# A change to a kernel

A Trainium2 kernel in raw Bass. Each change is traced through the code before it is run; then its result is given, and at the end why.

## The inputs

From the reference program:

~~~python
D_MODEL = 1024
BATCH = 1
SEQ = 256
DEPTH = 2
GDN_HEADS = D_MODEL // 256
GDN_DK = 128
GDN_DV = 128
GDN_CONV = 4
GDN_CHUNK = 64
MOBA_HEADS = D_MODEL // 128
MOBA_DH = 64
MOBA_BLOCK = 256
MOBA_TOPK = 3
MOBA_QCHUNK = 32
ROPE_DIMS = MOBA_DH // 4
ROPE_THETA = 500000.0
GDN_QK_W = GDN_HEADS * GDN_DK
GDN_V_W = GDN_HEADS * GDN_DV
MOBA_W = MOBA_HEADS * MOBA_DH
D_MIX = GDN_V_W + MOBA_W
IN_SPLITS = (GDN_QK_W, GDN_QK_W, GDN_V_W, GDN_HEADS, GDN_HEADS, GDN_V_W, MOBA_W, MOBA_W, MOBA_W)
N_IN = sum(IN_SPLITS)
D_FF = 256 * ((8 * D_MODEL // 3 + 255) // 256)
FFN_CONV = 3
DEEPNORM_ALPHA = (2 * DEPTH) ** 0.25
DEEPNORM_BETA = (8 * DEPTH) ** -0.25
LN_EPS = 1e-5
NORM_EPS = 1e-6
DEPTH_2 = 1
HEAD_DIM = 64
N_DIFF_HEADS = D_MODEL // 2 // (2 * HEAD_DIM)
DIFF_WIDTH = N_DIFF_HEADS * 2 * HEAD_DIM
N_DIL_HEADS = D_MODEL // 2 // HEAD_DIM
DIL_WIDTH = N_DIL_HEADS * HEAD_DIM
MIX_WIDTH = DIFF_WIDTH + DIL_WIDTH
DIL_PATTERNS = ((128, 1), (512, 4), (2048, 16))
def setup_inputs(seed=0):
    out = dict(first_inputs(seed))
    for name, value in second_inputs(seed + 1).items():
        if name != "x":
            out[name + "_2"] = value
    return out
def setup_inputs(seed=0):
    import zlib
    import numpy as np
    out = dict(_drawn_inputs(seed))
    spreads = {}
    factors = {'gdn_norm_g': 5.669,
     'ffn_conv_b': 5.227,
     'norm1_g_2': 2.776,
     'lam_q2_2': 5.885,
     'lam_k2_2': 4.862,
     'subln_g_2': 4.244,
     'norm2_g_2': 3.745,
     'norm_f_g_2': 2.871}
    for name, (base, spread) in spreads.items():
        noise = np.random.default_rng([zlib.crc32(name.encode()), seed]).standard_normal(out[name].shape)
        drawn = base * np.exp(spread * noise) if base else spread * noise
        out[name] = __import__('jax').numpy.asarray(drawn.astype(out[name].dtype))
    for name, factor in factors.items():
        out[name] = (out[name] * factor).astype(out[name].dtype)
    return out
~~~

## The kernel

This version passes the check below. Parts that the changes do not touch are left out, as marked.

~~~python
import numpy as np
from contextlib import ExitStack
import concourse.bass as bass
from concourse import mybir
F32 = mybir.dt.float32
U32 = mybir.dt.uint32
ACT = mybir.ActivationFunctionType
ALU = mybir.AluOpType
AX = mybir.AxisListType
P = 128
S = 256
T = S // P
D = 1024
KT = D // P
# ... lines 15 to 17 left out
CHUNK = 64
FF = 2816
# ... lines 20 to 22 left out
NE, CAP = 16, 32
BUCKETS, BIAS_HEADS = 32, 12
# ... lines 25 to 28 left out
RING = 4
# ... lines 30 to 42 left out
KP = FT // 2
PAIR_AT = [(u, kk, n) for u, n in enumerate(DOWN_PAIRS) for kk in range(n)]
# ... lines 45 to 47 left out
LAST_ORDER = (1, 6, 2, 5, 3, 7, 4)
UNITS_IN_2 = [0, 512, 1024, 1536, 2048, 2560]
GU_RING = 4
# ... lines 51 to 57 stand in the diff
FIRST_PAIR_BANKS = (6, 7)
BLOCK_BANKS = (3, 2)
UP_RING = 3
POOL_PAIRS = 2
UP_PLACE = {1: (0, 0), 2: (0, 1), 6: (0, 2), 5: (0, 3), 3: (1, 0), 7: (1, 1), 4: (1, 2)}
# ... lines 63 to 70 stand in the diff
H2_BANKS = (0, 1, 4, 5)
HID_BANKS, OUT_BANK = (3, 4, 6), (4, 0)
def constants():
    i = np.arange(P)[:, None]
    j = np.arange(P)[None, :]
    same = (i // CHUNK) == (j // CHUNK)
    neg = lambda ok: np.where(ok, 0.0, NEG)
    token, b = i % CHUNK, np.arange(CHUNK)[None, :]
    parts = {
# ... lines 80 to 112 left out
    return np.ascontiguousarray(np.concatenate([np.asarray(a, np.float32) for a in parts.values()], 1)), at
def bias_tables():
    rel = np.arange(-(S - 1), S + 1)
    n = np.abs(rel)
    half, exact = BUCKETS // 2, BUCKETS // 4
# ... lines 118 to 141 left out
def build(nc, a, out, scratch, CAT):
    ctx = ExitStack()
    with ctx:
        free = SBUF_FLOATS
        arena = ctx.enter_context(nc.sbuf_tensor("arena", [P, free], F32))
        banks = ctx.enter_context(nc.psum_tensor("bank", [P, 8 * 512], F32))
        ps = [banks[:, 512 * i:512 * i + 512] for i in range(8)]
        sems = {}
        def sem(name):
            if name not in sems:
                sems[name] = ctx.enter_context(nc.semaphore(name))
            return sems[name]
# ... lines 154 to 158 left out
            def take(self, *dims):
                n = int(np.prod(dims))
                assert self.at + n <= self.hi, (dims, self.at, n, self.hi)
                v = arena[:, self.at:self.at + n]
                self.at += n
                if len(dims) == 2:
                    v = v.rearrange("p (x y) -> p x y", y=dims[1])
                if len(dims) == 3:
                    v = v.rearrange("p (x y z) -> p x y z", y=dims[1], z=dims[2])
                if len(dims) == 4:
                    v = v.rearrange("p (x y z w) -> p x y z w", y=dims[1], z=dims[2], w=dims[3])
                return v
# ... lines 171 to 174 left out
        ident, ones = table("ident"), table("ones")
# ... lines 176 to 178 left out
        mixT = keep.take(KT, S)
# ... lines 180 to 183 left out
        neg_max, exp_sum, inv_sum = keep.take(4, 2), keep.take(4, 2), keep.take(4, 2)
        ring_at = keep.at
        ring = keep.take(RING, SLOT)
# ... lines 187 to 194 stand in the diff
            return v if n is None else v.rearrange("p (k n) -> p k n", n=n)
        layer_scratch = Region(after_ring, free)
        ln_g, ln_b = layer_scratch.take(D), layer_scratch.take(D)
# ... lines 198 to 242 left out
        def down_blocks(i):
            u, kk, n = PAIR_AT[i]
            wt = slot(U_DOWN + u, 1024)
            weights = wt[:, kk, 0:512], wt[:, kk, 512:], wt[:, n + kk, 0:512], wt[:, n + kk, 512:]
            rows = hidT[:, i, 0:P], hidT[:, i, P:S], hidT[:, KP + i, 0:P], hidT[:, KP + i, P:S]
            return (weights, rows) + tuple([y[:, k, :] for k in range(3)] for y in (hidden_sums[i % SUM_RING], weight_sums[i % SUM_RING]))
        second_scratch = Region(after_experts_ring, free)
        gain = second_scratch.take(D)
        c_tiny = second_scratch.take(320)
        bias_dil = Region(second_scratch.at, free).take(2 * H, 3 * P)
        normed_rows = second_scratch.take(T, D)
        out_quarters = second_scratch.take(D // 4)
        after_quarters = second_scratch.take(2 * H * 3 * P - T * D - D // 4)
        gate_up_extra = second_scratch.take(2, FF)
# ... lines 257 to 268 left out
        expert_gate = mix_flat[:, 0:HALF]
        ahead_gate = expert_gate, const[:, CAT["cum"][0]:CAT["cum"][0] + HALF]
        expert_x = xT.rearrange("p x y -> p (x y)")[:, 0:KT * CAP].rearrange("p (k s) -> p k s", s=CAP)
        placing = xT.rearrange("p x y -> p (x y)")[:, 256:512]
        hidden_t = xT.rearrange("p x y -> p (x y)")[:, 512:512 + (HT + 1) * 64].rearrange("p (k s) -> p k s", s=64)
        hidden_flat = xT.rearrange("p x y -> p (x y)")[:, 512:1024]
        ahead_up = {(0, 0): hidden_flat, (0, 1): after_extra, (2, 0): after_quarters[:, 0:384], (2, 1): after_quarters[:, 384:768]}
# ... lines 276 to 281 stand in the diff
            v = c_tiny[:, second_tiny_at[0]:second_tiny_at[0] + n]
            second_tiny_at[0] += n
            assert second_tiny_at[0] <= 320
            return v if len(dims) == 1 else v.rearrange("p (x y) -> p x y", y=dims[1])
        router_w = second_tiny(KT, NE)
        router_gain = second_tiny(KT)
        sum_sq, inv_rms = second_tiny(T), second_tiny(T)
# ... lines 289 to 292 left out
        router, rmax, rsum = second_tiny(T, NE + 1), second_tiny(T), second_tiny(T)
        slots, chosen_pair, places = second_tiny(T, NE + 1), second_tiny(T, 2), second_tiny(2)
# ... lines 295 to 300 left out
        def _(sp):
            sp.sem_inc(sem("rows_used"), ROW_UNITS)
# ... lines 303 to 314 left out
            def stream(l, u, halves, before=None):
                name, value = before or (used(l, u - RING) if u >= RING else used(l - 1, UNITS + u - RING))
                sp.wait_ge(sem(name), value)
                for to_, from_ in halves:
                    sp.dma_start(to_, from_).then_inc(sem(f"slot_in{u % RING}"), 16)
# ... lines 320 to 323 left out
            def rows(w, l, k0, n, u):
# ... lines 325 to 330 left out
            for l in range(DEPTH):
                name, value = used(l - 1, UNITS - RING)
                sp.wait_ge(sem(name), value)
                def first_blocks(lo, hi):
                    return sp.dma_start(slot(0)[:, lo * D:hi * D], a["first_in"][l, :, lo * D:hi * D])
                if l == 0:
                    first_blocks(0, 1).then_inc(sem("first_columns"), 16)
                    sp.dma_start(xT[:, 4:8, :], a["x_t"][:, 4:8, :]).then_inc(sem("xT_in1"), 16)
# ... lines 339 to 342 left out
                for u in (2, 1) + tuple(range(3, len(UNITS_IN))):
                    name = UNITS_IN[u]
                    stream(l, u, columns(a["w_in"], l, OFF[name], AB_COLUMNS if name == "ab" else 512, u))
                    if u == RING - 1:
                        if l:
                            sp.wait_ge(sem("x_rows"), at(l, "x_rows", 2))
                        sp.dma_start(conv_w, a["conv_columns"][l]).then_inc(sem("conv_in"), 16)
                        for i in range(2):
                            for to_, name_ in ((dt_bias, "gdn_dt_bias"), (a_log, "gdn_a_log")):
                                sp.dma_start(to_[CHUNK * i:CHUNK * i + CHUNK, :], a[name_][bass.ds(l, 1), i, :].broadcast_to([CHUNK, PAIRS])).then_inc(sem("small_in"), 16)
                        sp.dma_start(norm_gain, a["gdn_norm_g"][bass.ds(l, 1), :].rearrange("o p -> p o")).then_inc(sem("small_in"), 16)
                        sp.dma_start(ln_g, bcast(a["ln1_g"], l, D)).then_inc(sem("ln1_in"), 16)
                        sp.dma_start(ln_b, bcast(a["ln1_b"], l, D)).then_inc(sem("ln1_in"), 16)
                        if l == 0:
                            for t in range(T):
                                sp.dma_start(x[:, t, :], a["x"][0, t * P:(t + 1) * P, :]).then_inc(sem("x_in"), 16)
                for i in range(2):
                    stream(l, U_OUT + i, rows(a["w_out"], l, 4 * i, 4, U_OUT + i))
                for i in range(11):
# ... lines 362 to 366 left out
                    if i == RING - 1:
                        sp.wait_ge(sem("x_rows"), at(l, "x_rows", 4))
                        sp.dma_start(ln_g, bcast(a["ln2_g"], l, D)).then_inc(sem("ln2_in"), 16)
                        sp.dma_start(ln_b, bcast(a["ln2_b"], l, D)).then_inc(sem("ln2_in"), 16)
                k0 = 0
                for i, n in enumerate(DOWN_PAIRS):
                    s = slot(U_DOWN + i, 1024)
                    low, high = (a["w_down"][bass.ds(l, 1), k * P:(k + n) * P, :].rearrange("o (k p) n -> p (o k) n", p=P) for k in (k0, KP + k0))
                    stream(l, U_DOWN + i, [(s[:, 0:n], low), (s[:, n:2 * n], high)])
                    k0 += n
            for u, c in enumerate(UNITS_IN_2):
                stream(DEPTH, u, columns(a["w_in_2"], 0, c, 512, u), ("projected_2", 2 * (u - RING + 1)) if u >= RING else None)
# ... lines 379 to 405 stand in the diff
            gate_ahead(1)
            up_ahead(0, 1)
# ... lines 408 to 418 stand in the diff
            sp.wait_ge(sem("logits"), T)
            up_ahead(0, 0)
            def stream_gate_up(e, ks, ahead=0):
                for k in ks:
                    sp.wait_ge(sem("gate_up_free"), e * KT + (ahead * KT + k + 1))
                    gate_up(e, k, (k + GU_RING - 1) % GU_RING, ahead)
            def stream_down(e, ks, ahead=0):
                for k in ks:
                    sp.wait_ge(sem("down_free"), e * DOWNS + (ahead * DOWNS + k + 1))
                    down(e, k, ahead)
            for k in range(GU_RING + 1, KT):
                sp.wait_ge(sem("gate_up_free"), k)
                if k > EXTRA + 1:
# ... lines 432 to 445 stand in the diff
            with sp.Fori(1, NE - 2) as e:
                stream_gate_up(e, range(1, KT), 1)
                stream_down(e, range(D_RING), 1)
# ... lines 449 to 455 stand in the diff
                    sp.wait_ge(sem("final_rows"), 2 * t + h + 1)
                    sp.dma_start(out[0, t * P:(t + 1) * P, cs], x[:, t, cs]).then_inc(sem("stored"), 16)
            sp.wait_ge(sem("stored"), 32 * T)
        @block.gpsimd
        def _(pool):
            pool.dma_start(bucket_table[0:BUCKETS + 1, :], a["bias_table"]).then_inc(sem("bias_in"), 16)
            pool.dma_start(bucket_bias[0:BUCKETS, :], a["rel_bias_2"]).then_inc(sem("bias_in"), 16)
# ... lines 463 to 465 left out
            def up_sums(l, j):
                u = U_UP + j // 2
                r, first = u % RING, 16 if u % RING == 0 else 0
                pool.wait_ge(sem(f"slot_in{r}"), l * (UNITS // RING * 32 - first) + 32 * (u // RING + 1) - first)
# ... lines 470 to 481 left out
            def down_sums(l, i):
                u = U_DOWN + PAIR_AT[i][0]
                r, first = u % RING, 16 if u % RING == 0 else 0
                pool.wait_ge(sem(f"slot_in{r}"), l * (UNITS // RING * 32 - first) + 32 * (u // RING + 1) - first)
# ... lines 486 to 516 left out
            pool.dma_start(gain, a["norm1_g_2"].broadcast_to([P, D])).then_inc(sem("gain_in"), 16)
# ... lines 518 to 522 left out
            pool.dma_start(subln_gain, a["subln_g_2"].broadcast_to([P, P])).then_inc(sem("second_small_in"), 16)
            for n, name in enumerate(("lam_q1_2", "lam_k1_2", "lam_q2_2", "lam_k2_2")):
                pool.dma_start(lambda_vectors[:, n, :], a[name].broadcast_to([P, DH])).then_inc(sem("second_small_in"), 16)
            pool.dma_start(router_w, a["w_router_2"][0].rearrange("(k p) e -> p k e", p=P)).then_inc(sem("second_small_in"), 16)
# ... lines 527 to 532 left out
            pool.dma_start(gain, a["norm2_g_2"].broadcast_to([P, D])).then_inc(sem("gain_in"), 16)
            pool.wait_ge(sem("h2_rows"), T)
            pool.dma_start(gain, a["norm_f_g_2"].broadcast_to([P, D])).then_inc(sem("gain_in"), 16)
# ... lines 536 to 550 left out
        def out_read(l, pairs, pi):
            kind = pairs[pi][0]
            done = sum(1 for k_, _ in pairs[:pi + 1] if k_ == kind)
            return (sem("diff_read"), done) if kind == "diff" else (sem("attended_read"), at(l, "attended_read", done))
        @block.tensor
        def _(pe):
# ... lines 557 to 573 left out
            def channels(u, j0, bank, t=None, step=1, half=None):
                w = slot(u, 512)
                lo, n = (0, S) if t is None else (t * P, P)
# ... lines 577 to 581 left out
            def tokens(u, t, bank, half=None):
                w = slot(u, 512)
                for k in range(KT) if half is None else range(KT // 2 * half, KT // 2 * (half + 1)):
                    last = mm(ps[bank][:, :], xT[:, k, t * P:(t + 1) * P], w[:, k, :], start=(k == 0), stop=(k == KT - 1))
                return last
# ... lines 587 to 647 left out
            def attention(l, pairs, at_step={}, after_step={}):
                n = 2 * len(pairs)
                for i in range(n + 4):
                    if i < n:
                        kind, pr = pairs[i // 2]
                        q, k, _, E, PT = attention_operands(kind)
                        banks, before = score_banks(kind, i), i - (2 if kind == "causal" else 1)
# ... lines 655 to 663 left out
                    if 2 <= i < n + 2:
                        b = i - 2
                        kind, pr = pairs[b // 2]
                        E = attention_operands(kind)[3]
# ... lines 668 to 675 left out
                    if i >= 5 and i % 2 == 1:
                        pi = (i - 5) // 2
                        kind, pr = pairs[pi]
                        _, _, v, _, PT = attention_operands(kind)
# ... lines 680 to 698 left out
            def first_channels(j0, bank, t=None):
                w = slot(0).rearrange("p (j k n) -> p j k n", k=KT, n=P)
                lo, n = (0, S) if t is None else (t * P, P)
# ... lines 702 to 726 left out
            for l in range(DEPTH):
# ... lines 728 to 809 left out
                def blocks(t):
# ... lines 811 to 911 left out
                def mix_half(n):
                    m, half = n // 2, n % 2
# ... lines 914 to 1039 left out
            def diff_mix_half(q):
                m, half = q // 2, q % 2
# ... lines 1042 to 1096 left out
            for t in range(T):
                pe.wait_ge(sem("affinities"), t + 1)
                tr(ps[6 + t][0:NE, t * P:(t + 1) * P], router[:, t, 0:NE], ident).then_inc(sem("affinities_transposed"), 1)
            keep_clock(4)
            def token_columns(tokens, ready, bank, done):
# ... lines 1102 to 1104 left out
                last.then_inc(sem(done), 1)
# ... lines 1106 to 1109 left out
            def rows_gathered(done):
                for t in range(T):
                    pe.wait_ge(sem("one_hot"), T * done - T + t + 1)
# ... lines 1113 to 1115 left out
                pe.wait_ge(sem("pair_ready"), done)
# ... lines 1117 to 1119 left out
            def gathered_transposed(done):
                pe.wait_ge(sem("gathered_copied"), done)
                for h in range(2):
                    last = tr(ps[7][:, 256 + h * P:256 + (h + 1) * P], gathered[:, h * P:(h + 1) * P], ident)
                last.then_inc(sem("gathered_transposed"), 1)
            pe.wait_ge(sem("h2_rows"), T)
            rows_gathered(1)
# ... lines 1127 to 1148 stand in the diff
                        for q in range(4):
                            c = (q % 2) * HALF + c0
                            w = weights[:, q // 2, c:c + n]
                            if first and k == EXTRA + 1 and q < 2:
                                w = ahead_gate[q][:, c0:c0 + n]
                            elif first and k == EXTRA + 1 and b != 1:
                                w = ahead_up[b, q % 2]
                            last = mm(ps[b][32 * q:32 * q + 32, 0:n], expert_x[:, k, :], w, start=(k == 0), stop=(k == KT - 1))
                    last.then_inc(sem("gate_up_free"), 1)
                for b, (c0, n) in enumerate(PIECES):
                    pe.wait_ge(sem("expert_hidden"), e * 3 + b + 1)
# ... lines 1160 to 1192 stand in the diff
            def copy_x1T(l, n):
                act.wait_ge(sem("x1_transposed"), at(l, "x1_transposed", 2 * n + 2))
                f(xT[:, 4:8, P:2 * P], ps[7][:, :].rearrange("p (x y) -> p x y", y=P), ACT.Copy).then_inc(sem("x1_copied"), 1)
            def attention(l, pairs, at_step={}, first_in_step={}):
                n = 2 * len(pairs)
                for i in range(n + 5):
                    if i in first_in_step:
                        first_in_step[i]()
                    if i < n:
                        E = attention_operands(pairs[i // 2][0])[3]
# ... lines 1203 to 1209 left out
                    if 2 <= i < n + 2:
                        b = i - 2
                        kind, pr = pairs[b // 2]
                        PT = attention_operands(kind)[4]
# ... lines 1214 to 1228 left out
            for l in range(DEPTH):
# ... lines 1230 to 1238 left out
                def silu(i):
                    act.wait_ge(sem("convolved"), at(l, "convolved", i + 1))
                    v = qkv[:, CONV_CHANNELS[i]:CONV_CHANNELS[i] + 2, :]
                    if i in (2, 3):
                        to_ = v
                    else:
                        by_block = (key_blocks if i < 2 else value_blocks).rearrange("p (c g) i b -> p g i c b", g=PAIRS)
                        to_, v = by_block[:, i % 2], v.rearrange("p i (c b) -> p i c b", b=CHUNK)
                    f(to_, v, ACT.Silu).then_inc(sem("channels_silu"), 1)
                def read(i, dst, func=ACT.Copy):
                    act.wait_ge(sem("projected"), at(l, "projected", i + 1))
                    f(dst, ps[DENSE[i][2]][:, :], func).then_inc(sem("projection_read"), 1)
                def pair_of(y, i):
                    return y[:, 2 * (i % 2):2 * (i % 2) + 2, :].rearrange("p x y -> p (x y)")
                def scaled_rows(dst, scale, bank, half, done):
# ... lines 1254 to 1256 left out
                    last.then_inc(sem(done), 1)
# ... lines 1258 to 1287 left out
                f(q_squares, qkv[:, 0:4, :], ACT.Square).then_inc(sem("squares"), 1)
# ... lines 1289 to 1304 left out
                for half in range(2):
                    act.wait_ge(sem("kv_rows"), at(l, "kv_rows", 3 + half))
# ... lines 1307 to 1366 left out
                if l == DEPTH - 1:
                    act.wait_ge(sem("x_rows"), at(l, "x_rows", 5))
                    f(mix_flat[:, 0:D], x[:, 0, :], ACT.Square, accum_out=sum_sq[:, 0:1])
                    act.drain()
                    f(inv_rms[:, 0:1], sum_sq[:, 0:1], ACT.Sqrt, scale=1.0 / D, bias=norm_eps).then_inc(sem("first_rms_root"), 1)
                layer_norm_root(1, 1)
            L = DEPTH
            def rms(n, t):
                if n == 0:
                    act.wait_ge(sem("x_rows"), at(L, "x_rows", t + 1))
# ... lines 1377 to 1384 stand in the diff
                act.drain()
                f(inv_rms[:, t:t + 1], sum_sq[:, t:t + 1], ACT.Sqrt, scale=1.0 / D, bias=norm_eps).then_inc(sem("rms_root"), 1 if n else 2)
            rms(0, 1)
            copy_x1T(L, 0)
            def copy_projected(n):
                u, i = n // 2, n % 2
                dst = (qaT, kaT, va, qdT, kdT, vd)[u]
# ... lines 1392 to 1409 left out
            attention(L, SECOND_PAIRS, {i: lambda n=n: copy_projected(n) for i, n in SECOND_READS.items()}
                      | {i: lambda pi=pi: diff_squares(pi) for pi, i in enumerate((8, 9, 11))} | {13: diff_roots, 16: lambda: diff_mixed(1)},
                      {15: lambda: diff_mixed(0)})
            def copy_gathered(done):
                act.wait_ge(sem("rows_gathered"), done)
                f(gathered, ps[7][:, 0:256], ACT.Copy).then_inc(sem("gathered_copied"), 1)
            for t in range(T):
                rms(1, t)
            for t in range(T):
# ... lines 1419 to 1425 stand in the diff
                for b, (c0, n) in enumerate(PIECES):
# ... lines 1427 to 1435 stand in the diff
        @block.vector
        def _(v):
            w = nc.vector
            def attention(l, pairs, at_step={}):
                n = 2 * len(pairs)
                for i in range(n + 5):
# ... lines 1442 to 1458 left out
                    if 1 <= i <= n:
                        b = i - 1
                        kind, pr = pairs[b // 2]
                        E = attention_operands(kind)[3]
# ... lines 1463 to 1465 left out
                        if kind == "diff":
# ... lines 1467 to 1470 left out
                            w.scalar_tensor_tensor(E[:, b % 4, 0, :], E[:, b % 4, 0, :], inv_sum[:, b % 4, 0:1], E[:, b % 4, 1, :], ALU.mult, ALU.add).then_inc(sem("probs"), 1)
# ... lines 1472 to 1566 left out
            for l in range(DEPTH):
# ... lines 1568 to 1637 left out
                def half(y, t):
# ... lines 1639 to 1717 left out
                w.scalar_tensor_tensor(out_arg, out_sq, 1.0 / DK, query_eps, ALU.mult, ALU.add).then_inc(sem("output_args"), 1)
# ... lines 1719 to 1725 left out
                def partial(m):
                    v.wait_ge(sem("mix_partial"), at(l, "mix_partial", m + 1))
                    xs = x[:, m // 2, (m % 2) * 512:(m % 2 + 1) * 512]
                    w.scalar_tensor_tensor(xs, xs, ALPHA, ps[m % 2][:, :], ALU.mult, ALU.add).then_inc(sem("partial_added"), 1)
# ... lines 1730 to 1736 left out
                def down_sums(i):
                    u, kk, n = PAIR_AT[i]
                    if kk == 0:
                        r, k = (U_DOWN + u) % RING, (U_DOWN + u) // RING
                        first = 16 if r == 0 else 0
                        v.wait_ge(sem(f"slot_in{r}"), l * (UNITS // RING * 32 - first) + 32 * (k + 1) - first)
# ... lines 1743 to 1768 left out
                def up_summed(j):
                    pair = FIRST_PAIR_BANKS if j == AHEAD else PAIR_BANKS[j % 2]
                    v.wait_ge(sem("up_product"), at(l, "up_product", j + 1))
                    to_ = ps[BLOCK_BANKS[j % 2]].rearrange("p (x y) -> p x y", y=P)
                    first, even, odd_, third = (up_blocks[:, n:n + 1, :] for n in range(4))
# ... lines 1774 to 1782 left out
                    w.tensor_tensor(to_[:, 2:3, :], third, block(pair, 4), ALU.subtract).then_inc(sem("up_summed"), 1)
# ... lines 1784 to 1809 left out
            def rms(n, t, dst, done):
                if n and t == 0:
                    v.wait_ge(sem("gain_in"), 16 * (n + 1))
# ... lines 1813 to 1822 stand in the diff
            v.wait_ge(sem("second_small_in"), 112)
            w.tensor_mul(router_w, router_w, router_gain.unsqueeze(2).broadcast_to([P, KT, NE]))
            w.memset(slots[:, :, NE:NE + 1], 0.0)
            w.memset(router[:, :, NE:NE + 1], 0.0)
            w.tensor_copy(chosen_pair[:, :, 0], table("tok_col"))
            for n in range(2):
                w.tensor_mul(lambda_vectors[:, 2 * n, :], lambda_vectors[:, 2 * n, :], lambda_vectors[:, 2 * n + 1, :])
            w.tensor_scalar(subln_gain, subln_gain, 1.0 - LAMBDA_INIT, None, ALU.mult)
# ... lines 1831 to 1871 left out
            def router_bias(t):
# ... lines 1873 to 1875 left out
                w.tensor_mul(rmax[:, t:t + 1], rmax[:, t:t + 1], inv_rms[:, t:t + 1]).then_inc(sem("router_bias"), 1)
            def affinities(t):
# ... lines 1878 to 1880 left out
                w.tensor_scalar(router[:, t, 0:NE], router[:, t, 0:NE], rsum[:, t:t + 1], None, ALU.mult).then_inc(sem("affinities"), 1)
# ... lines 1882 to 1907 left out
            def one_hot_rows(e):
                for t in range(T):
                    w.tensor_scalar(one_hot[:, t, :], table("slot"), slots[:, t, bass.ds(e, 1)], None, ALU.is_equal).then_inc(sem("one_hot"), 1)
            def tokens(done):
                v.wait_ge(sem("places_found"), done)
                w.tensor_copy(places, ps[2][:, 400:402])
                v.wait_ge(sem("gathered_transposed"), done)
                w.tensor_copy(expert_x.rearrange("p (q h) s -> p h q s", h=2), ps[7][:, 256:512].rearrange("p (h q s) -> p h q s", q=4, s=CAP)).then_inc(sem("expert_tokens"), 1)
            def placing_ready():
                v.drain()
                w.tensor_scalar(placing, table("tok_row"), places[:, 0:1], places[:, 1:2], ALU.is_equal, ALU.mult).then_inc(sem("placing_ready"), 1)
            one_hot_rows(0)
            w.tensor_copy(chosen_pair[:, :, 1:2], router[:, :, 0:1]).then_inc(sem("pair_ready"), 1)
# ... lines 1921 to 1956 stand in the diff
    nc = bacc.Bacc("TRN2", target_bir_lowering=False, num_devices=1)
    consts, cat = constants()
# ... lines 1959 to 1964 stand in the diff
    arrays["first_in"] = np.ascontiguousarray(first.transpose(0, 2, 3, 1, 4).reshape(DEPTH, P, 4 * D))
    taps = [np.asarray(inputs[name]).reshape(DEPTH, -1, P) for name in ("gdn_conv_w", "ffn_conv_w", "ffn_conv_b")]
    arrays["conv_columns"] = np.ascontiguousarray(np.concatenate(taps, 1).transpose(0, 2, 1))
    for name in _INS:
        v = np.ascontiguousarray(inputs[name])
        if name in ("gdn_dt_bias", "gdn_a_log"):
            v = np.ascontiguousarray(v.reshape(DEPTH, PAIRS, 2).transpose(0, 2, 1))
        arrays[name] = v.reshape(1, -1) if v.ndim == 1 else v
# ... lines 1973 to 1978 left out
~~~

## The check

Each version is built for the chip and then run in the instruction-level simulator with its race detector on. The run must end, and the outputs must be finite and agree with the reference within bounds. A version can fail by a data race, a semaphore race, a deadlock, NaN or inf, wrong values, a read of memory that it has not written, or a refusal by the build. The simulator fills memory that was never written with NaN and refuses most reads of bytes that still belong to an earlier tile. The race detector takes semaphore waits and drains, with what follows from them, as order. Queue order serves between TensorE's matmuls and transposes, except in the row-tile case below; on another engine it does not order a compute instruction's write after an earlier compute instruction's read, whatever the distance. It also counts as data races, when nothing orders them, two engines on one PSUM bank and 32-partition quadrant, reads included; two matmuls from different row tiles of one tiling mode into one bank and quadrant; and two Pool instructions in which different Q7 cores both read or both write the same 16 partitions, the cores being counted from each operand's start partition. A wait on an engine's compute instruction covers its earlier compute instructions. Most reads of SBUF or PSUM bytes last written under another tensor's name are refused, padding included.

## Change 1, to the kernel above

~~~diff
--- before.py
+++ after.py
@@ -51,7 +51,12 @@
 HALF = FF // 2
 HT = HALF // P
 PIECES = [(0, 512), (512, 512), (1024, 384)]
-DOWN_CHUNKS = [(1024, 3), (0, 2), (256, 2), (512, 2), (768, 2)]
+DOWN_CHUNKS = [(0, 4), (512, 4), (1024, 3)]
+SPLIT = 1
+LAST_ROWS = [(0, 0, 4), (1, 0, 4), (2, 0, 2), (2, 2, 1)]
+LAST_SLOT = (3, 0, 1)
+LAST_X = (((0, 0), (0, 2), (0, 3)), ((1, 0), (1, 1)), ((1, 2),), ((1, 3),))
+LAST_SIGNAL = [(3, 512), (0, 528), (1, 528), (4, 32)]
 D_RING, DOWNS = len(DOWN_CHUNKS), 2 * len(DOWN_CHUNKS)
 UP_BANKS = (0, 1, 4)
 PAIR_BANKS = {0: (4, 5), 1: (0, 1)}
@@ -63,8 +68,6 @@
 SECOND_BANKS = (0, 1, 4, 5, 4, 5, 4, 5, 4, 5, 4, 5)
 SECOND_FILL = {**{i: range(3 * i, 3 * i + 3) for i in range(8)}, 8: (24,), 9: (25,), 10: (26, 27), 11: (28, 29), 12: (30, 31)}
 SECOND_READS = {1: 4, 2: 5, 3: 6, 5: 7, 6: 8, 7: 9, 10: 10, 12: 11}
-FIRST_ORDER = (1, 2, 0, 3, 4)
-FIRST_LAST = max(DOWNS // 2 + FIRST_ORDER.index(b) for b in range(3)) + 1
 AHEAD = 3
 EXTRA = GU_RING
 ROWS_BANKS = (2, 3, 6, 7)
@@ -187,8 +190,7 @@
         after_ring = keep.at
         gate_up_ring = Region(ring_at, free).take(GU_RING, 2, FF)
         down_region = Region(ring_at + GU_RING * 2 * FF, free)
-        down_ring = [down_region.take(r, D) for _, r in DOWN_CHUNKS[1:] + DOWN_CHUNKS[:1]]
-        down_ring = down_ring[-1:] + down_ring[:-1]
+        down_ring = [down_region.take(r, D) for _, r in DOWN_CHUNKS]
         after_experts_ring = down_region.at
         def slot(u, n=None):
             v = ring[:, u % RING, :]
@@ -276,6 +278,8 @@
         hidden = xT.rearrange("p x y -> p (x y)")[:, 1280:1280 + 6 * P].rearrange("p (m n) -> p m n", n=P)
         gathered = mix_flat[:, HALF:HALF + 256]
         one_hot = mix_flat[:, HALF + 256:HALF + 512].rearrange("p (t n) -> p t n", n=P)
+        final_rows_at = [banks[:, 512 * b:512 * b + 2048].rearrange("p (q n) -> p q n", q=4)[:, :, 256:512] for b in OUT_BANK]
+        last_down = [gate_up_ring[:, s_].rearrange("p g n -> p (g n)")[:, 0:r * D].rearrange("p (r n) -> p r n", n=D) for s_, (_, r) in zip(LAST_SLOT, DOWN_CHUNKS)]
         second_tiny_at = [0]
         def second_tiny(*dims):
             n = int(np.prod(dims))
@@ -379,27 +383,30 @@
             sp.sem_inc(sem("gate_up_free"), GU_RING)
             sp.sem_inc(sem("down_free"), D_RING)
             def gate_up(e, k, slot_, ahead=0):
-                to_ = gate_up_extra if slot_ == EXTRA else gate_up_ring[:, slot_]
-                for n, w in enumerate(("w_gate_2", "w_up_2")):
-                    sp.dma_start(to_[:, n, :], a[w][0, ahead:][bass.ds(e, 1), k * P:(k + 1) * P, :].rearrange("o p n -> (o p) n")
-                                 ).then_inc(sem(f"gu_in{slot_}"), 16)
+                to_ = (gate_up_extra if slot_ == EXTRA else gate_up_ring[:, slot_]).rearrange("p g n -> p (g n)")
+                sp.dma_start(to_, a["gate_up"][ahead:][bass.ds(e, 1), k * P:(k + 1) * P, :].rearrange("o p n -> (o p) n")
+                             ).then_inc(sem(f"gu_in{slot_}"), 16)
             def down(e, j, ahead=0):
                 b = j % D_RING
                 c0, r = DOWN_CHUNKS[b]
                 lo = j // D_RING * HALF + c0
                 sp.dma_start(down_ring[b].rearrange("p r n -> p (r n)"), a["w_down_2"][0, ahead:][bass.ds(e, 1), lo:lo + r * P, :].rearrange("o (p r) n -> (o p) (r n)", p=P)
                              ).then_inc(sem(f"d_in{b}"), 16)
+            def first_down_rows(r0):
+                c0, r = DOWN_CHUNKS[SPLIT]
+                rows_ = a["w_down_2"][0, 0, c0:c0 + r * P, :].rearrange("(p r) n -> p r n", r=r)
+                sp.dma_start(down_ring[SPLIT][:, r0:r0 + 2, :], rows_[:, r0:r0 + 2, :]).then_inc(sem(f"d_in{SPLIT}"), 16)
             def gate_ahead(half):
-                sp.dma_start(ahead_gate[half], a["w_gate_2"][0, 0, (EXTRA + 1) * P:(EXTRA + 2) * P, half * HALF:half * HALF + HALF]).then_inc(sem("gate_ahead_in"), 16)
+                sp.dma_start(ahead_gate[half], a["gate_up"][0, (EXTRA + 1) * P:(EXTRA + 2) * P, half * HALF:half * HALF + HALF]).then_inc(sem("gate_ahead_in"), 16)
             def up_ahead(b, half):
                 c0, n = PIECES[b]
-                lo = half * HALF + c0
-                sp.dma_start(ahead_up[b, half], a["w_up_2"][0, 0, (EXTRA + 1) * P:(EXTRA + 2) * P, lo:lo + n]).then_inc(sem("gate_ahead_in"), 16)
+                lo = FF + half * HALF + c0
+                sp.dma_start(ahead_up[b, half], a["gate_up"][0, (EXTRA + 1) * P:(EXTRA + 2) * P, lo:lo + n]).then_inc(sem("gate_ahead_in"), 16)
             gate_up(0, 4, EXTRA)
             for i in range(2):
                 stream(DEPTH, 6 + i, rows(a["w_out_2"], 0, 4 * i, 4, 6 + i), ("projected_2", 2 * (3 + i)))
-            for k in (0, D_RING - 1):
-                down(0, k)
+            down(0, D_RING - 1)
+            first_down_rows(2)
             sp.wait_ge(sem("projected_2"), 12)
             gate_up(0, 0, 0)
             sp.wait_ge(sem("scores_biased"), at(DEPTH, "scores_biased", 2 * H))
@@ -408,11 +415,10 @@
             sp.wait_ge(sem("attended"), at(DEPTH, "attended", 8))
             gate_up(0, 1, 1)
             gate_up(0, 3, 3)
-            down(0, 1)
+            down(0, 0)
             sp.wait_ge(sem("rows_used"), (DEPTH + 1) * ROW_UNITS + 2)
             gate_up(0, 2, 2)
-            for k in range(2, D_RING - 1):
-                down(0, k)
+            first_down_rows(0)
             gate_ahead(0)
             up_ahead(2, 0)
             up_ahead(2, 1)
@@ -432,14 +438,11 @@
                     gate_up(0, k, (k - 1) % GU_RING)
                     continue
                 c0, n = PIECES[1]
-                w_ = a["w_up_2"][0, 0, k * P:(k + 1) * P, :].rearrange("p (h n) -> p h n", n=HALF)[:, :, c0:c0 + n]
-                sp.dma_start(gate_up_ring[:, 0, 1, :].rearrange("p (h n) -> p h n", n=HALF)[:, :, c0:c0 + n], w_).then_inc(sem("gu_in0"), 32)
-            stream_gate_up(1, range(0, 2))
-            for i, b in enumerate(FIRST_ORDER):
-                sp.wait_ge(sem("down_free"), D_RING + i + 1)
-                down(0, D_RING + b)
-            stream_gate_up(1, range(2, KT))
-            sp.wait_ge(sem("down_free"), D_RING + FIRST_LAST)
+                w_ = a["gate_up"][0, k * P:(k + 1) * P, FF:].rearrange("p (h n) -> p h n", n=HALF)[:, :, c0:c0 + n]
+                sp.dma_start(gate_up_ring[:, 0, 1, :].rearrange("p (h n) -> p h n", n=HALF)[:, :, c0:c0 + n], w_).then_inc(sem("gu_in0"), 16)
+            stream_gate_up(1, range(0, 3))
+            stream_down(0, range(D_RING, DOWNS))
+            stream_gate_up(1, range(3, KT))
             stream_down(1, range(D_RING))
             stream_gate_up(2, range(1))
             stream_down(1, range(D_RING, DOWNS))
@@ -449,7 +452,14 @@
                 stream_gate_up(e, range(1), 2)
                 stream_down(e, range(D_RING, DOWNS), 1)
             stream_gate_up(NE - 1, range(1, KT))
-            stream_down(NE - 1, range(DOWNS))
+            stream_down(NE - 1, range(D_RING))
+            for i, (b, r0, n) in enumerate(LAST_ROWS):
+                if r0 == 0:
+                    sp.wait_ge(sem("gate_up_free"), GU_RING + (NE - 1) * KT + KT // 2 + b + 1)
+                c0, r = DOWN_CHUNKS[b]
+                lo = HALF + c0
+                rows_ = a["w_down_2"][0, NE - 1, lo:lo + r * P, :].rearrange("(p r) n -> p r n", r=r)
+                sp.dma_start(last_down[b][:, r0:r0 + n, :], rows_[:, r0:r0 + n, :]).then_inc(sem(f"gu_in{LAST_SIGNAL[i][0]}"), 16)
             for t in range(T):
                 for h in range(2):
                     cs = slice(h * 512, (h + 1) * 512)
@@ -1127,22 +1137,31 @@
             gathered_transposed(1)
             def keep_clock_on_rows():
                 mm(ps[1][:, :], ident, normed_rows[:, 0, 0:512], start=True, stop=True)
-            def expert(e, first=False):
+            def down_rows(b, half, weights, r0, n, last):
+                c0 = DOWN_CHUNKS[b][0] // P
+                for r in range(r0, r0 + n):
+                    for q in range(4):
+                        done = mm(ps[5][32 * q:32 * q + 32, 0:256], hidden_t[:, c0 + r, 32 * half:32 * half + 32], weights[:, r, 256 * q:256 * q + 256],
+                                  start=(half == 0 and b == 0 and r == 0), stop=(last and r == r0 + n - 1))
+                return done
+            def rows_of_x(t, q):
+                mm(ps[OUT_BANK[t] + q][:, 256:512], ident, x[:, t, 256 * q:256 * q + 256], start=True, stop=False)
+            def expert(e, first=False, last_one=False):
                 pe.wait_ge(sem("expert_tokens"), e + 1)
                 if not first:
                     pe.wait_ge(sem("expert_added"), e * T)
                 for k in range(KT):
                     if first and k == EXTRA:
                         s_, weights = EXTRA, gate_up_extra
-                        pe.wait_ge(sem(f"gu_in{EXTRA}"), 32)
+                        pe.wait_ge(sem(f"gu_in{EXTRA}"), 16)
                     elif first:
                         n = k if k < EXTRA else k - 1
                         s_, weights = n % GU_RING, gate_up_ring[:, n % GU_RING]
-                        pe.wait_ge(sem(f"gu_in{s_}"), 32 * (n // GU_RING + 1))
+                        pe.wait_ge(sem(f"gu_in{s_}"), 16 * (n // GU_RING + 1))
                     else:
                         n = k + GU_RING - 1
                         s_, weights = n % GU_RING, gate_up_ring[:, n % GU_RING]
-                        pe.wait_ge(sem(f"gu_in{s_}"), e * (KT // GU_RING * 32) + 32 * (n // GU_RING))
+                        pe.wait_ge(sem(f"gu_in{s_}"), e * (KT // GU_RING * 16) + 16 * (n // GU_RING))
                     if first and k == EXTRA + 1:
                         pe.wait_ge(sem("gate_ahead_in"), 6 * 16)
                     for b, (c0, n) in enumerate(PIECES):
@@ -1160,33 +1179,39 @@
                     for m in (2 * b, 2 * b + 1):
                         last = tr(ps[HID_BANKS[b]][:, (m % 2) * P:(m % 2 + 1) * P], hidden[:, m, :], ident)
                     last.then_inc(sem("expert_hidden_transposed"), 1)
-                for j in range(DOWNS):
-                    half, b = j // D_RING, FIRST_ORDER[j % D_RING] if first else j % D_RING
-                    c0, n = DOWN_CHUNKS[b]
+                for j in range(D_RING if last_one else DOWNS):
+                    half, b = j // D_RING, j % D_RING
                     if half == 0:
-                        pe.wait_ge(sem("expert_hidden_copied"), e * 3 + c0 // 512 + 1)
-                    if j > D_RING + 1:
+                        pe.wait_ge(sem("expert_hidden_copied"), e * 3 + b + 1)
+                    if j > D_RING:
                         keep_clock_on_rows()
-                    pe.wait_ge(sem(f"d_in{b}"), e * 32 + 16 * (half + 1))
-                    for r in range(n):
-                        for q in range(4):
-                            last = mm(ps[5][32 * q:32 * q + 32, 0:256], hidden_t[:, c0 // P + r, 32 * half:32 * half + 32], down_ring[b][:, r, 256 * q:256 * q + 256],
-                                      start=(j == 0 and r == 0), stop=(j == DOWNS - 1 and r == n - 1))
-                    last.then_inc(sem("down_free"), 1)
-                    if j == D_RING - 1:
+                        keep_clock_on_rows()
+                    pe.wait_ge(sem(f"d_in{b}"), e * 32 + 16 * (half + 1) + (16 if b == SPLIT else 0))
+                    down_rows(b, half, down_ring[b], 0, DOWN_CHUNKS[b][1], j == DOWNS - 1).then_inc(sem("down_free"), 1)
+                    if j == D_RING - 1 and not last_one:
                         rows_gathered(e + 2)
                     if j == D_RING:
                         gathered_transposed(e + 2)
+                if last_one:
+                    for i, (b, r0, n) in enumerate(LAST_ROWS):
+                        for t, q in LAST_X[i]:
+                            rows_of_x(t, q)
+                        pe.wait_ge(sem(f"gu_in{LAST_SIGNAL[i][0]}"), LAST_SIGNAL[i][1])
+                        last = down_rows(b, 1, last_down[b], r0, n, i == len(LAST_ROWS) - 1)
+                    last.then_inc(sem("down_free"), D_RING)
+                    rows_of_x(0, 1)
                 pe.wait_ge(sem("placing_ready"), e + 1)
                 pe.wait_ge(sem("expert_out"), 2 * e + 2)
                 for t in range(T):
                     for q in range(4):
                         rows = slice(32 * q, 32 * q + 32)
-                        last = mm(ps[OUT_BANK[t] + q][:, 0:256], placing[rows, t * P:(t + 1) * P], out_quarters[rows, :], start=True, stop=True)
+                        to_ = ps[OUT_BANK[t] + q][:, 256:512] if last_one else ps[OUT_BANK[t] + q][:, 0:256]
+                        last = mm(to_, placing[rows, t * P:(t + 1) * P], out_quarters[rows, :], start=not last_one, stop=True)
                     last.then_inc(sem("expert_placed"), 1)
             expert(0, True)
-            with pe.Fori(1, NE) as e:
+            with pe.Fori(1, NE - 1) as e:
                 expert(e)
+            expert(NE - 1, last_one=True)
         @block.scalar
         def _(act):
             f = nc.scalar.activation
@@ -1377,8 +1402,11 @@
                 elif n == 1:
                     act.wait_ge(sem("second_rows"), t + 1)
                 else:
-                    act.wait_ge(sem("expert_added"), NE * T - T + t + 1)
-                f(normed_rows[:, t, :], x[:, t, :], ACT.Square, accum_out=sum_sq[:, t:t + 1])
+                    act.wait_ge(sem("expert_placed"), NE * T - T + t + 1)
+                if n == 2:
+                    f(normed_rows[:, t, :].rearrange("p (q n) -> p q n", q=4), final_rows_at[t], ACT.Square, accum_out=sum_sq[:, t:t + 1])
+                else:
+                    f(normed_rows[:, t, :], x[:, t, :], ACT.Square, accum_out=sum_sq[:, t:t + 1])
                 if n == 1:
                     act.wait_ge(sem("h2_transposed"), 2 * t + 1)
                     f(xT[:, 0:4, t * P:(t + 1) * P], ps[H2_BANKS[2 * t]][:, :].rearrange("p (x y) -> p x y", y=P), ACT.Copy).then_inc(sem("h2_copied"), 1)
@@ -1419,7 +1447,7 @@
                 act.wait_ge(sem("router_bias"), t + 1)
                 f(router[:, t, 0:NE], ps[2 + t][:, 0:NE], ACT.Exp, scale=inv_rms[:, t:t + 1], bias=rmax[:, t:t + 1], accum_out=rsum[:, t:t + 1]).then_inc(sem("router_exps"), 1)
             copy_gathered(1)
-            with act.Fori(0, NE) as e:
+            def expert(e, last_one=False):
                 for b, (c0, n) in enumerate(PIECES):
                     act.wait_ge(sem("gate_up_free"), GU_RING + e * KT + KT)
                     f(expert_gate[0:64, c0:c0 + n], ps[b][0:64, 0:n], ACT.Silu).then_inc(sem("expert_silu"), 1)
@@ -1427,9 +1455,13 @@
                     act.wait_ge(sem("expert_hidden_transposed"), e * 3 + b + 1)
                     last = f(hidden_t[:, 4 * b:4 * b + 4, :], ps[HID_BANKS[b]][:, 0:S].rearrange("p (x y) -> p x y", y=64), ACT.Copy)
                     last.then_inc(sem("expert_hidden_copied"), 1)
-                copy_gathered(e + 2)
+                if not last_one:
+                    copy_gathered(e + 2)
                 act.wait_ge(sem("down_free"), e * DOWNS + DOWNS + D_RING)
                 f(out_quarters[0:64, :], ps[5][0:64, 0:256], ACT.Copy).then_inc(sem("expert_out"), 1)
+            with act.Fori(0, NE - 1) as e:
+                expert(e)
+            expert(NE - 1, last_one=True)
             f(root_table, ln_eps, ACT.Sqrt)
             for t in range(T):
                 rms(2, t)
@@ -1813,10 +1845,13 @@
                 v.wait_ge(sem("rms_root"), 2 * n + t + 1)
                 w.reciprocal(inv_rms[:, t:t + 1], inv_rms[:, t:t + 1])
                 v.drain()
-                parts = 2 if n == 2 else 1
-                for h in range(parts):
-                    cs = slice(h * D // parts, (h + 1) * D // parts)
-                    w.scalar_tensor_tensor(dst[:, t, cs], x[:, t, cs], inv_rms[:, t:t + 1], gain[:, cs], ALU.mult, ALU.mult).then_inc(sem(done), 1)
+                if n < 2:
+                    w.scalar_tensor_tensor(dst[:, t, :], x[:, t, :], inv_rms[:, t:t + 1], gain, ALU.mult, ALU.mult).then_inc(sem(done), 1)
+                    return
+                for h in range(2):
+                    cs = slice(h * 512, h * 512 + 512)
+                    to_, gain_ = (y.rearrange("p (q n) -> p q n", q=2) for y in (dst[:, t, cs], gain[:, cs]))
+                    w.scalar_tensor_tensor(to_, final_rows_at[t][:, 2 * h:2 * h + 2, :], inv_rms[:, t:t + 1], gain_, ALU.mult, ALU.mult).then_inc(sem(done), 1)
             L = DEPTH
             rms(0, 1, normed_rows, "h1_rows")
             copy_x1T(L, 0)
@@ -1921,36 +1956,38 @@
             tokens(1)
             w.memset(hidden[64:P, 5, :], 0.0)
             v.drain()
-            def expert(e):
-                one_hot_rows(e + 1)
-                w.tensor_copy(chosen_pair[:, :, 1:2], router[:, :, bass.ds(e + 1, 1)]).then_inc(sem("pair_ready"), 1)
+            def expert(e, last_one=False):
+                if not last_one:
+                    one_hot_rows(e + 1)
+                    w.tensor_copy(chosen_pair[:, :, 1:2], router[:, :, bass.ds(e + 1, 1)]).then_inc(sem("pair_ready"), 1)
                 placing_ready()
                 for b, (c0, n) in enumerate(PIECES):
                     v.wait_ge(sem("expert_silu"), e * 3 + b + 1)
                     for odd in range(2):
                         m = 2 if odd == 0 or b < 2 else 1
-                        if b < 2:
-                            blocks = lambda y: y.rearrange("p (s n r) -> p r s n", n=P, r=2)[:, odd, :, :]
-                        else:
-                            blocks = lambda y: y.rearrange("p (n r) -> p r n", r=3)[:, odd::2, :]
+                        blocks = lambda y: y.rearrange("p (n r) -> p r n", n=P)[:, odd::2, :]
                         last = w.tensor_mul(hidden[64 * odd:64 * odd + 64, 2 * b:2 * b + m, :], blocks(expert_gate[0:64, c0:c0 + n]), blocks(ps[b][64:P, 0:n]))
                     last.then_inc(sem("expert_hidden"), 1)
-                tokens(e + 2)
+                if not last_one:
+                    tokens(e + 2)
                 v.wait_ge(sem("down_free"), e * DOWNS + DOWNS + D_RING)
                 w.tensor_copy(out_quarters[64:P, :], ps[5][64:P, 0:256]).then_inc(sem("expert_out"), 1)
+                if last_one:
+                    return
                 for t in range(T):
                     v.wait_ge(sem("expert_placed"), e * T + t + 1)
                     xs = x[:, t, :].rearrange("p (q n) -> p q n", q=4)
                     w.tensor_add(xs, xs, banks[:, 512 * OUT_BANK[t]:512 * OUT_BANK[t] + 2048].rearrange("p (q n) -> p q n", q=4)[:, :, 0:256]).then_inc(sem("expert_added"), 1)
                 v.drain()
-            with v.Fori(0, NE) as e:
+            with v.Fori(0, NE - 1) as e:
                 expert(e)
+            expert(NE - 1, last_one=True)
             for t in range(T):
                 rms(2, t, x, "final_rows")
 _INS = ["x", "w_in", "gdn_a_log", "gdn_dt_bias", "gdn_norm_g", "w_out", "ln1_g", "ln1_b", "w_up",
         "w_down", "ln2_g", "ln2_b", "norm1_g_2", "w_in_2", "lam_q1_2", "lam_k1_2",
-        "lam_q2_2", "lam_k2_2", "subln_g_2", "w_out_2", "rel_bias_2", "norm2_g_2", "w_router_2", "w_gate_2",
-        "w_up_2", "w_down_2", "norm_f_g_2"]
+        "lam_q2_2", "lam_k2_2", "subln_g_2", "w_out_2", "rel_bias_2", "norm2_g_2", "w_router_2",
+        "w_down_2", "norm_f_g_2"]
 def kernel(**inputs):
     import concourse.bacc as bacc
     from concourse.bass_utils import run_bass_kernel_spmd
@@ -1959,6 +1996,7 @@
     table, takes = bias_tables()
     arrays = {"consts": consts, "bias_table": table, "takes": takes}
     arrays["norm2_columns"] = np.ascontiguousarray(np.asarray(inputs["norm2_g_2"]).reshape(KT, P).T)
+    arrays["gate_up"] = np.concatenate([np.asarray(inputs["w_gate_2"])[0], np.asarray(inputs["w_up_2"])[0]], 2)
     rows = np.asarray(inputs["x"])[0]
     arrays["x_t"] = np.ascontiguousarray(rows.T.reshape(KT, P, S).transpose(1, 0, 2))
     first = np.asarray(inputs["w_in"])[:, :, OFF["k"]:OFF["k"] + 512].reshape(DEPTH, KT, P, 4, P)
~~~

### Trace

1. Hunks in order.
- Constants: `DOWN_CHUNKS` becomes 4, 4, 3 rows, so `D_RING`=3 and `DOWNS`=6; new `SPLIT`, `LAST_*`; `FIRST_ORDER` goes.
- `down_ring` in chunk order, still 11·D floats.
- New views `final_rows_at` (PSUM columns 256:512, banks 4-7 and 0-3) and `last_down` (gate-up slots 3, 0, 1).
- SP: one DMA per `gate_up` (16, not 32), `first_down_rows`, new stream order, `LAST_ROWS` DMAs on `gu_in3/0/1/4`.
- PE: `down_rows`, `rows_of_x`, peeled last expert, new thresholds.
- ACT and DVE: peeled last expert, final `rms` from PSUM, `blocks` with r=4.
- Host: concatenated `gate_up` array.

2. Do the early down loads hit live ring slots? The down region starts 4·2·2816=22528 floats after `ring_at`. The old physical order was 2,2,2,2,3 rows; before `projected_2` 12 it loaded index 0 (rows 8-10) and index 4 (rows 6-7). After `attended` it loaded rows 0-1, after `rows_used` rows 2-5. The new code first loads chunk 2 (rows 8-10) and `first_down_rows(2)` (rows 6-7). After `attended`, `down(0, 0)` writes rows 0-3, and after `rows_used` rows 4-5. Rows 2-3 (floats 24576 to 26624) therefore move ahead of `sp.wait_ge(sem("rows_used"), ...)`.

3. What occupies those floats? `SLOT` is left out. `last_down` and units of KT·512=4096 suggest a small slot, but `down_blocks` uses 2n rows of 1024, and `after_experts_ring` is separate from `after_ring`. The gate-up waits give hints. Slot 0 (0 to 5632) needs only `projected_2` 12. Slots 1 (5632 to 11264) and 3 (16896 to 22528) need `attended`, and slot 2 (11264 to 16896) needs `rows_used`. Units 6 and 7 (`w_out_2`) sit in ring slots 2 and 3. With `SLOT`=4096 they span 8192 to 16384, which would overlap gate-up slot 1, loaded before `rows_used`, so `SLOT` is larger. With `SLOT` near 5632, unit 7 would begin at 16896 and collide with gate-up slot 3, unless unit 7 uses other bytes. The mapping and the owner of rows 2-5 are left out. The old code held rows 2-5 until `rows_used` while releasing rows 0-1 earlier. That may be a real dependency or plain bandwidth ordering; the printed lines do not decide it.

4. `gu_in` counts. Expert 0: k=0..3 give slots 0..3 (16 each), k=4 gives `gu_in4` 16, k=5 gives slot 0 a second 16, k=6 and k=7 slots 1 and 2. PE waits 16·(n//4+1): k=5, n=4 gives 32, which matches. For e≥1 the slot is (k+3)%4: k=0 uses slot 3 with wait e·32, and e=1 needs 32 (16 from expert 0, 16 from this load). For k=1, slot 0, the wait is 32e+16=48, the third load. After expert 15, slots 0-2 stand at 32·16=512. Slot 3 stands at 16+15·32=496. `LAST_SIGNAL` (3,512), (0,528), (1,528), (4,32) are each one DMA more. The fourth DMA uses its own semaphore, so two in-flight transfers never share one.

5. Are the `last_down` slots free? The wait is 4+120+4+b+1=129+b. `gate_up_free` equals 4 plus the finished k-steps, so 129 means expert 15 has finished k=0..4. Slot 3 is last read at k=4 ((4+3)%4=3), slot 0 at k=5 (130) and slot 1 at k=6 (131). The r0=2 DMA goes to slot 1 after the same wait. 4·1024=4096 ≤ 5632 fits. The same waits follow the PE's earlier `gu_in` waits, so the increments are ordered.

6. `d_in` counts. b=1 receives two first loads (32), and PE waits 0+16+16=32, the full sum of both. The next load on `d_in1` is j=4, gated by `down_free` 5, meaning PE j=1 is done; PE then waits 48. Expert 1 waits 64 for half 0, which matches. For b=0 and b=2 the waits are 32e+16 and 32e+32. `stream_down` waits 6e+j+1, which with the initial 3 means the chunk three places back has been read.

7. SP deadlock? `stream_gate_up(1, 0..2)` waits 9..11, inside expert 0's total of 12. The downs j=3..5 wait 4..6. `stream_gate_up(1, 3..7)` waits 12..16, and 13 and above need expert 1 running, whose k=0..3 loads are already issued. Its first down loads come afterwards at `down_free` 7..9, and PE reaches k=7 without them. No cycle arises. For the last expert `down_free` is 3+90+3+3=99, and ACT and DVE wait 90+6+3=99.

8. Layout. The DMA `(p r)` puts weight row c0+p·r+ri on partition p. `blocks` with `n=P` gives column n·4+ri for b<2; odd=0 picks r 0 and 2 into partitions 0:64 of `hidden` 2b and 2b+1, odd=1 picks r 1 and 3. After the transpose, block m holds r=2m' and 2m'+1, so `hidden_t[4b+r]` is row r, matching `c0+r` with c0=4b. For b=2, r=3 is as before. The wait `e*3+b+1` matches the chunk. `start` fires at half 0, b 0, r 0 for each quadrant of bank 5.

9. PSUM occupancy for `rows_of_x`. Group 0 writes banks 4, 6, 7. Banks 4 and 6 were copied by ACT (`expert_hidden_copied` to 48, waited at j=2). Bank 7 was read by `tokens(16)`, covered by `expert_tokens` 16, by `copy_gathered(16)`, covered by `gathered_copied`, and last by expert 14's `tensor_add` for t=0, covered by `expert_added` 30. Banks 0-2 were read by Silu and `tensor_mul`, covered by `expert_hidden`. Bank 3 was copied. `x` is ordered by `expert_added` 30. `keep_clock_on_rows` into bank 1 is not run for the last expert.

10. `rows_of_x(0, 1)` writes bank 5, columns 256:512, all 128 partitions. It is issued directly after `last.then_inc(sem("down_free"), D_RING)` and before `pe.wait_ge(sem("expert_out"), 2 * e + 2)`. That same increment releases ACT's copy of `ps[5][0:64, 0:256]` and DVE's copy of `ps[5][64:P, 0:256]`. Does anything order the matmul against those reads? The increment covers only earlier PE instructions, and the matmul comes later; PE waits for the readers only afterwards. The Trainium skill, "PSUM — Partial Sum Buffer", states that two engines on one bank and quadrant collide even at disjoint columns. This is an unordered PE write against ACT and DVE reads of bank 5, on every schedule.

11. Remaining places. The placing matmuls accumulate with `start=False` onto bits set by `rows_of_x`. They use row tiles 32q while the earlier `rows_of_x` are full-array, a different tiling mode. The final ACT `rms` waits `expert_placed` 31+t; t=0 reads banks 4-7 while PE writes banks 0-3. DVE follows `rms_root`, and its read of banks 4-7 overlaps ACT on banks 0-3 only. Each DVE op has one PSUM input, which is legal.

12. Weighing. Counts, slots and layout close. Step 3 is undecided and would also be a data race. Step 10 shows a certain PSUM bank conflict in the last expert. The forecast is failure by a data race on bank 5.

Verdict before the run: it fails with a data race (chance of passing: 6 in 100).

### Result

The version failed with a data race.

~~~text
PsumBankConflict: PSUM bank conflict (core 0): DVE READ(bank) and the earlier PE WRITE(bank) both use PSUM bank 5, partitions 64-95, and nothing orders them: the earlier instruction is PE instruction #6738 and engine DVE is only synchronized with PE instructions through #6737.
Prior Instruction I-5622 :  PE Matmult out=[dt.float32@bank_set+2816:[[4096, 128], [1, 256]]] in=[dt.float32@arena_set+2574:[[53200, 128], [1, 256]], dt.float32@arena_set:[[53200, 128], [1, 128]]] start_tensor_calc=True stop_tensor_calc=False tile_size=(128, 128) tile_position=(0, 0) 
Current Instruction I-8840 : DVE TensorCopy wait:S[down_free]>=99 out=[dt.float32@arena_set+3450501:[[53200, 64], [1, 256]]] in=[dt.float32@bank_set+264704:[[4096, 64], [1, 256]]]  update:S[expert_out]++1
Prior Instruction Traceback:
  File 
~~~

## Trying a fix

Step 10 found this fault. PE #6738, the full-array write of `x` columns from 256, is `rows_of_x(0, 1)`. The DVE copy from partitions 64-127 waits `down_free` 99, which covers PE only through #6737. The write must follow both `expert_out` increments.

~~~diff
--- before.py
+++ after.py
@@ -1200,7 +1200,8 @@
                         last = down_rows(b, 1, last_down[b], r0, n, i == len(LAST_ROWS) - 1)
                     last.then_inc(sem("down_free"), D_RING)
-                    rows_of_x(0, 1)
                 pe.wait_ge(sem("placing_ready"), e + 1)
                 pe.wait_ge(sem("expert_out"), 2 * e + 2)
+                if last_one:
+                    rows_of_x(0, 1)
                 for t in range(T):
                     for q in range(4):
~~~

At e=15 the PE waits for `expert_out` 32, which both copies of bank 5 must reach, before `rows_of_x(0, 1)`. The matmul still precedes the placing matmul with `start=False`, so its bits are set. Neither copy waits for it, so no cycle arises, and no count changes. The other seven `rows_of_x` banks are released by earlier waits. Remaining risk: a later fault in the final `rms` reads, or wrong values, hidden so far. Chance of passing: 88 in 100.

The patched version passed the check.

The run confirms the repair under the check; a chip run was not made. The patch cures the fault by making PE wait for both copies before it returns to bank 5. It adds no wait, only moves one matmul behind an existing pair, and gives up the overlap of that matmul with the copies. The other seven `rows_of_x` matmuls keep their early places.

## Why change 1 failed

The rule is in the Trainium skill, "PSUM — Partial Sum Buffer": two engines on one bank and quadrant collide even at disjoint columns. On a chip (not run), an overlap raises `PSUM_COLLISION` and the reader mostly gets wrong data.

Before the change, every expert wrote bank 5 again only after `pe.wait_ge(sem("expert_out"), 2 * e + 2)`, so both copies were finished by then.

The trace in hindsight. The forecast of the trace was right. Step 10 decided it; step 7 had the release count.

Step 3 does not hold in "which would overlap gate-up slot 1, loaded before `rows_used`, so `SLOT` is larger". Gate-up slot 1 ends at 11264 and, of the two units, meets only unit 6 (8192 to 12288). Gate-up slot 2 reaches into unit 7 (12288 to 16384) and waits for `rows_used`. The printed lines do not show that unit 6 is still needed after `attended`, so 4096 is not excluded.

The patched version leaves the early down loads as they were and passes, so in the simulator the doubt over rows 2-3 is no race. Step 9's cover for the other banks and step 11's accumulation across tiling modes also stand in it.

To carry over. When a matmul is added after the increment that releases another engine's PSUM copy, compute its bank and quadrants. Where they meet those of the copy, check that a wait orders the two, PE on the copy or the copy on the matmul; disjoint columns of the same bank give no protection.
